# A change to a kernel

A Trainium2 kernel in Tile for eight cores. Each change is traced through the code before it is run; then its result is given, and at the end why.

## The inputs

From the reference program:

~~~python
D_MODEL = 2048
BATCH = 1
SEQ = 512
DEPTH = 1
HEAD_DIM = 128
ATTN_HEADS = 8
ATTN_KV_HEADS = 2
ATTN_WIDTH = ATTN_HEADS * HEAD_DIM
KV_WIDTH = ATTN_KV_HEADS * HEAD_DIM
DN_HEADS = 8
DN_KEY_DIM = 128
DN_VAL_DIM = 128
DN_KEY_WIDTH = DN_HEADS * DN_KEY_DIM
DN_VAL_WIDTH = DN_HEADS * DN_VAL_DIM
MIX_WIDTH = ATTN_WIDTH + DN_VAL_WIDTH
N_DIR = 2
DN_QKV_WIDTH = 2 * DN_KEY_WIDTH + DN_VAL_WIDTH
IN_WIDTH = ATTN_WIDTH + 2 * KV_WIDTH + DN_QKV_WIDTH + DN_VAL_WIDTH + 2 * N_DIR * DN_HEADS
SHORT_CONV = 3
FFN_CONV = 3
D_FF = 5632
GRID_W = 64
ROPE_THETA = 10000.0
Q_BLOCK = 128
DN_CHUNK = 64
NORM_EPS = 1e-6
N_MOD = 6
kernel_name = "hymba_axial_gqa_gated_deltanet_convffn_adaln"
_drawn_inputs = setup_float32
def setup_float32(seed: int = 0) -> dict:
    key = jax.random.key(0)
    ks = jax.random.split(key, 17)
    f32 = jnp.float32
    nrm = lambda k_, shape, s: jax.random.normal(k_, shape, f32) * s
    x = jax.random.normal(ks[0], (BATCH, SEQ, D_MODEL), f32)
    c = jax.random.normal(ks[1], (BATCH, D_MODEL), f32)
    w_ada = nrm(ks[2], (DEPTH, D_MODEL, N_MOD * D_MODEL), D_MODEL ** -0.5)
    b_ada = nrm(ks[3], (DEPTH, N_MOD * D_MODEL), 0.02)
    w_in = nrm(ks[4], (DEPTH, D_MODEL, IN_WIDTH), D_MODEL ** -0.5)
    attn_q_norm = 1.0 + nrm(ks[5], (DEPTH, HEAD_DIM), 0.02)
    attn_k_norm = 1.0 + nrm(ks[6], (DEPTH, HEAD_DIM), 0.02)
    dn_conv_w = nrm(ks[7], (DEPTH, SHORT_CONV, DN_QKV_WIDTH), SHORT_CONV ** -0.5)
    dn_A_log = jnp.log(jax.random.uniform(ks[8], (DEPTH, N_DIR, DN_HEADS), f32, 1.0, 16.0))
    dt = jnp.exp(jax.random.uniform(ks[9], (DEPTH, N_DIR, DN_HEADS), f32,
                                    float(np.log(1e-3)), float(np.log(1e-1))))
    dn_dt_bias = dt + jnp.log(-jnp.expm1(-dt))
    dn_norm_w = 1.0 + nrm(ks[10], (DEPTH, DN_VAL_DIM), 0.02)
    w_out = nrm(ks[11], (DEPTH, MIX_WIDTH, D_MODEL), MIX_WIDTH ** -0.5)
    w_up = nrm(ks[12], (DEPTH, D_MODEL, 2 * D_FF), D_MODEL ** -0.5)
    w_ffn_conv = nrm(ks[13], (DEPTH, FFN_CONV, 2 * D_FF), FFN_CONV ** -0.5)
    b_ffn_conv = nrm(ks[14], (DEPTH, 2 * D_FF), 0.02)
    w_down = nrm(ks[15], (DEPTH, D_FF, D_MODEL), D_FF ** -0.5)
    final_norm = 1.0 + nrm(ks[16], (D_MODEL,), 0.02)
    return {"x": x, "c": c, "w_ada": w_ada, "b_ada": b_ada, "w_in": w_in,
            "attn_q_norm": attn_q_norm, "attn_k_norm": attn_k_norm, "dn_conv_w": dn_conv_w,
            "dn_A_log": dn_A_log, "dn_dt_bias": dn_dt_bias, "dn_norm_w": dn_norm_w,
            "w_out": w_out, "w_up": w_up, "w_ffn_conv": w_ffn_conv, "b_ffn_conv": b_ffn_conv,
            "w_down": w_down, "final_norm": final_norm}
def setup_float32(seed=0):
    import zlib
    import numpy as np
    out = dict(_drawn_inputs(seed))
    spreads = {}
    factors = {'attn_q_norm': 8.0,
     'attn_k_norm': 8.0,
     'dn_norm_w': 7.012,
     'b_ffn_conv': 4.912,
     'final_norm': 2.906}
    for name, (base, spread) in spreads.items():
        noise = np.random.default_rng([zlib.crc32(name.encode()), seed]).standard_normal(out[name].shape)
        drawn = base * np.exp(spread * noise) if base else spread * noise
        out[name] = __import__('jax').numpy.asarray(drawn.astype(out[name].dtype))
    for name, factor in factors.items():
        out[name] = (out[name] * factor).astype(out[name].dtype)
    return out
def setup_inputs():
    return {k: jnp.asarray(v).astype(jnp.bfloat16) for k, v in setup_float32(0).items()}
~~~

## The kernel

This version passes the check below. Parts that the changes do not touch are left out, as marked.

~~~python
import math
import ml_dtypes
import numpy as np
import concourse.bass as bass
from concourse import mybir
AF = mybir.ActivationFunctionType
ALU = mybir.AluOpType
BF = mybir.dt.bfloat16
F32 = mybir.dt.float32
MUL, ADD, SUB, MAX, MIN = ALU.mult, ALU.add, ALU.subtract, ALU.max, ALU.min
P = 128
S = 512
D = 2048
KT = 16
EPS = 1e-6
HD = 128
FW = 704
AW = 1024
KVW = 256
HOFF = KT * 2 * 704 * 2
KB = 1024
UPSEG = ((0, 704, 0), (640, 704, 704), (0, 640, 768))
def upcol(i):
    return i * P if i < 5 else (768 + (i - 5) * P if i < 10 else 640)
def input_shard_spec():
    return {"w_down": (None, ("core_a", "core_b", "hbm"), None)}
def _consts():
    i = np.arange(P)
    k, j = i[:, None], i[None, :]
    blk = 16
    kb, jb = k // blk, j // blk
    c = {}
    c["ident"] = (k == j)
    c["ones"] = np.ones((P, P))
    c["cmF"] = (k > j)
    c["cmB"] = (k < j)
    c["triF"] = (k <= j)
    c["triB"] = (k >= j)
    c["negF"] = np.where(k > j, -30000.0, 0.0)
    c["negB"] = np.where(k < j, -30000.0, 0.0)
    c["bdF"] = (kb == jb) & (k < j)
    c["bdB"] = (kb == jb) & (k > j)
    c["obF"] = kb < jb
    c["obB"] = kb > jb
    rot = np.zeros((P, P))
    for base in (0, 64):
        for a in range(32):
            rot[base + 32 + a, base + a] = -1.0
            rot[base + a, base + 32 + a] = 1.0
    c["rot"] = rot
    c["bsum"] = (k % 16) == (j % 16)
    names = list(c)
    arr = np.concatenate([np.asarray(c[n], np.float32) for n in names], axis=1)
    pos = np.arange(S)
    inv = 10000.0 ** (-np.arange(0, 64, 2, dtype=np.float32) / 64.0)
    ar = (pos // 64).astype(np.float32)[:, None] * inv
    ac = (pos % 64).astype(np.float32)[:, None] * inv
    cosT = np.concatenate([np.cos(ar), np.cos(ar), np.cos(ac), np.cos(ac)], 1).T
    sinT = np.concatenate([np.sin(ar), np.sin(ar), np.sin(ac), np.sin(ac)], 1).T
    sel = np.zeros((P, 2, 32), np.float32)
    for s_ in range(8):
        for q in range(16):
            for e in range(2):
                sel[s_ * 16 + q, e, e * 16 + q] = 1.0
    arr = np.concatenate([arr, cosT, sinT, sel.reshape(P, 64)], axis=1)
    return names, arr.astype(ml_dtypes.bfloat16)
M2K = {"P1": "w1", "Q1": "w2", "OT": "w4", "G1": "w5", "N": "w0", "NT": "w1", "H1": "w2", "NT2": "w3", "N2": "w5",
       "HH": "x0", "zv": "x1", "nw": "x2", "qdec": "x3", "Aq": "x4", "kdec": "x5",
# ... lines 69 to 72 left out
WOFF = {"dk": 84, "dq": 88, "dv": 92, "av": 96, "ak": 100, "aq": 104, "dz": 108, "gt": 112}
SILU, LNEXP = "silu_and_others", "natural_log_exp_and_others"
def kernel(tc, ins, outs):
    nc = tc.nc
    ctx_pools = []
    def pool(name, bufs=1, psum=False):
        g = tc.psum_pool(name=name, bufs=bufs) if psum else tc.sbuf_pool(name=name, bufs=bufs)
        p = g.__enter__()
        ctx_pools.append(g)
        return p
    pid = nc.sync.partition_id()
    vpid = nc.vector.partition_id()
    cst = pool("cst")
    M = pool("M")
# ... lines 87 to 90 left out
    dn = pool("dn")
    PS = {"mm": psA, "t": psB, "h": psH}
    def mt_(name, shape, off, dt=BF):
        return M.tile(shape, dt, name=name, offset=int(off * KB))
    def mm(out, lhsT, rhs, start=True, stop=True):
        return nc.tensor.matmul(out, lhsT, rhs, start=start, stop=stop)
    NOSYNC = mybir.DependencyInfo(mybir.DependencyClass.NoSync, mybir.DependencyReason.DATA)
    table = {"cur": None, "pre": None, "since": []}
    def use_table(need):
        if table["cur"] == need:
            return
        p = nc.scalar.preload_act_table_set(need)
        for i in table["since"]:
            tc.add_manual_dep(p.ins, i.ins.name, NOSYNC, reason="act table order")
        if table["pre"] is not None:
            tc.add_manual_dep(p.ins, table["pre"].ins.name, NOSYNC, reason="act table order")
        table.update(cur=need, pre=p, since=[])
    def act(out, in_, f, **kw):
        need = {AF.Silu: SILU, AF.Exp: LNEXP, AF.Ln: LNEXP}.get(f)
        if need:
            use_table(need)
        i = nc.scalar.activation(out, in_, f, **kw)
        if need:
            tc.add_manual_dep(i.ins, table["pre"].ins.name, NOSYNC, reason="act table order")
            table["since"].append(i)
        return i
    lastld = [None]
    def load(out, in_):
        i = nc.sync.dma_start(out=out, in_=in_)
        if lastld[0] is not None:
            tc.add_manual_dep(i.ins, lastld[0].ins.name, NOSYNC, reason="load order")
        lastld[0] = i
        return i
    def bankf(tag="mm"):
        return PS[tag].tile([P, S], F32, name=tag, tag=tag)
    def bankh(tag="t"):
        return PS[tag].tile([P, 1024], BF, name=tag, tag=tag)
    V = nc.vector
    G = nc.gpsimd
    flip = [0]
    def evac(out, in_):
        flip[0] ^= 1
        if flip[0]:
            V.tensor_copy(out, in_)
        else:
            act(out, in_, AF.Copy)
    use_table(SILU)
    names, arr = _consts()
    NCONST = arr.shape[1]
    cdram = nc.inline_tensor(arr, name="kconsts")
    ctile = cst.tile([P, NCONST], BF, name="ctile")
    C = {n: ctile[:, i * P:(i + 1) * P] for i, n in enumerate(names)}
    o0 = len(names) * P
    cosT = ctile[:, o0:o0 + S]
    sinT = ctile[:, o0 + S:o0 + 2 * S]
    sel = ctile[:, o0 + 2 * S:o0 + 2 * S + 64].rearrange("p (j m) -> p j m", j=2)
    ident = C["ident"]
    bs16 = C["bsum"][:, 0:16]
    GRP = [list(range(8))]
    modr = cst.tile([32, P], F32, name="modr")
    modg = cst.tile([16, P], F32, name="modg")
    mod2r = cst.tile([48, P], F32, name="mod2r")
    x_in = ins["x"]
    crow = cst.tile([KT, P], BF, name="crow")
    load(crow[:], ins["c"][0].rearrange("(k p) -> k p", p=P))
    nc.scalar.dma_start(out=ctile[:], in_=cdram[:, :])
    apid = nc.scalar.partition_id()
    badaR = cst.tile([6, 256], BF, name="badaR")
    nc.scalar.dma_start(out=badaR[:], in_=ins["b_ada"][0].rearrange("(j r c) -> j r c", j=6, r=8)[:, bass.ds(apid, 1), :].squeeze(1))
    xt = mt_("xt", [P, 4, D], 121)
    for t in range(4):
        load(xt[:, t, :], x_in[0, t * P:(t + 1) * P, :])
    wada_v = ins["w_ada"][0].rearrange("(k p) (j r c) -> p k j r c", p=P, j=6, r=8)
    ada_t = {}
    def load_ada(j, off):
        ada_t[j] = mt_(f"ada{j}", [P, KT, 256], off)
        load(ada_t[j][:], wada_v[:, :, j, bass.ds(pid, 1), :].squeeze(2))
    load_ada(1, 137)
    load_ada(0, 145)
# ... lines 170 to 174 left out
    def load_w(name, base, idx, n=P, after=None):
        t = mt_("w_" + name, [P, KT, n], WOFF[name])
        if after is not None:
            V.tensor_copy(t[0:1, 0, 0:1], after)
        load(t[:], win[:, :, bass.ds(idx * n + base, n)] if idx is not None else win[:, :, base:base + n])
        wq[name] = t
    load_w("gt", G0, None, 32)
    load_w("dk", QKV0 + 1024, pid)
    rowsT = cst.tile([P, P], BF, name="rowsT")
    V.memset(rowsT[:], 0.0)
    load(rowsT[0:9, :], ins["dn_conv_w"][0].rearrange("t (a h c) -> (t a) h c", a=3, h=8)[:, bass.ds(pid, 1), :].squeeze(1))
    load(rowsT[9:10, :], ins["attn_q_norm"][0:1, :])
    load(rowsT[10:11, :], ins["attn_k_norm"][0:1, :])
    dtb = cst.tile([P, 16], BF, name="dtb")
    load(dtb[:], ins["dn_dt_bias"].rearrange("a b c -> a (b c)").to_broadcast([P, 16]))
    alog = cst.tile([P, 16], BF, name="alog")
    load(alog[:], ins["dn_A_log"].rearrange("a b c -> a (b c)").to_broadcast([P, 16]))
    identf = cst.tile([P, P], F32, name="identf")
    V.tensor_copy(identf[:], ident)
    cc_g = tc.collective(replica_groups=GRP, shared_outs=[modr[:], modg[:]], sems=2)
    cc = cc_g.__enter__()
    def allgather(cc, dst, src, pat, sem, acq):
        inc = cc.remote_dma_broadcast_einops(dst, src, remote_sem=sem, repeat=pat)
        cc.wait_inc(sem, inc, acquire=[acq])
    def alltoall(cc, dst, src, pat, sem, acq):
        inc = cc.remote_dma_broadcast_einops(dst, src, remote_sem=sem, rearrange=pat)
        cc.wait_inc(sem, inc, acquire=[acq])
    pt = bankh()
    nc.tensor.transpose(pt[:, 0:KT], crow[:], ident[0:KT, 0:KT])
    cT = cst.tile([P, KT], BF, name="cT")
    act(cT[:], pt[:, 0:KT], AF.Silu)
    use_table(LNEXP)
    pt = bankh()
    nc.tensor.transpose(pt[:, 0:6], badaR[:, 0:128], ident[0:6, 0:6])
    nc.tensor.transpose(pt[:, 6:12], badaR[:, 128:256], ident[0:6, 0:6])
    badaT = cst.tile([P, 12], F32, name="badaT")
    V.tensor_copy(badaT[:], pt[:, 0:12])
    bview = badaT[:].rearrange("p (t j) -> p j t", t=2)
    def mod_send(js, nm, recv, sem, tag):
        n = len(js) * 2
        m = cst.tile([P, n], F32, name=nm)
        ps = PS[tag].tile([P, n], F32, name=tag, tag=tag)
        for a, j in enumerate(js):
            for t in range(2):
                for k in range(KT):
                    mm(ps[:, a * 2 + t:a * 2 + t + 1], ada_t[j][:, k, t * P:(t + 1) * P], cT[:, k:k + 1], k == 0, k == KT - 1)
        for a, j in enumerate(js):
            V.tensor_tensor(m[:, a * 2:a * 2 + 2], ps[:, a * 2:a * 2 + 2], bview[:, j, :], ADD)
        ps = PS[tag].tile([n, P], F32, name=tag, tag=tag)
        nc.tensor.transpose(ps[:], m[:], identf[:])
        mt = cst.tile([n, P], F32, name=nm + "t")
        V.tensor_copy(mt[:], ps[:])
        allgather(cc, recv[:], mt[:], "R f p -> S (R f) p", sem, recv[:])
        return mt
    def mod_recv(n, recv, tag):
        ps = PS[tag].tile([P, 8, n], F32, name=tag, tag=tag)
        nc.tensor.transpose(ps[:].rearrange("p r f -> p (r f)"), recv[:], identf[0:8 * n, 0:8 * n])
        return ps
    ss = cst.tile([P, 4], F32, name="ss")
    rx = cst.tile([P, 4], F32, name="rx")
    hn1 = mt_("hn1", [P, KT, S], 0)
    for t in range(4):
        junk = mt_("junk", [P, D], 24)
        if t % 2 == 0:
            act(junk[:], xt[:, t, :], AF.Square, accum_out=ss[:, t:t + 1])
        else:
            junk2 = mt_("junk2", [P, D], 28)
            V.scalar_tensor_tensor(junk2[:], xt[:, t, :], 1.0, xt[:, t, :], MUL, MUL, accum_out=ss[:, t:t + 1])
        act(rx[:, t:t + 1], ss[:, t:t + 1], AF.Ln, scale=1.0 / D, bias=epsc(nc, cst, EPS))
        act(rx[:, t:t + 1], rx[:, t:t + 1], AF.Exp, scale=-0.5)
        V.tensor_scalar(xt[:, t, :], xt[:, t, :], rx[:, t:t + 1], None, MUL)
        for k2 in range(2):
            pt = bankh("mm")
            for u in range(8):
                k = k2 * 8 + u
                nc.tensor.transpose(pt[:, u * P:(u + 1) * P], xt[:, t, k * P:(k + 1) * P], ident)
            evac(hn1[:, k2 * 8:k2 * 8 + 8, t * P:(t + 1) * P], pt[:].rearrange("p (u c) -> p u c", u=8))
    mod1t = mod_send([1, 0], "mod1", modr, cc.sems[0], "t")
    hold = mod1t[0:1, 0:1]
    load_w("dq", QKV0, pid, after=hold)
    load_w("dv", QKV0 + 2048, pid)
    kvh = pid // 4
    load_w("ak", AW, kvh)
    load_w("aq", 0, pid)
    load_w("av", AW + KVW, kvh)
    load_ada(2, 60)
    wout = mt_("wout", [P, 2, D], 113)
    load(wout[:], ins["w_out"][0].rearrange("(u r p) c -> p u r c", u=2, r=8)[:, :, bass.ds(pid, 1), :].squeeze(2))
    load_w("dz", Z0, pid)
    nwb = cst.tile([P, P], BF, name="nwb")
    load(nwb[:], ins["dn_norm_w"][0:1, :].to_broadcast([P, P]))
    xown = mt_("xown", [64, D], 153)
    xv = x_in[0].rearrange("(t r q) c -> t r q c", t=4, r=8)
    for t in range(4):
        load(xown[t * 16:(t + 1) * 16, :], xv[t, bass.ds(pid, 1), :, :].squeeze(0))
    load_ada(4, 36)
    load_ada(3, 44)
    load_ada(5, 52)
    modp = mod_recv(4, modr, "t")
    sc1 = cst.tile([P, KT], F32, name="sc1")
    sh1 = cst.tile([P, KT], F32, name="sh1")
    V.tensor_scalar(sc1[:].rearrange("p (r t) -> p r t", t=2), modp[:, :, 0:2], 1.0, None, ADD)
    V.tensor_copy(sh1[:].rearrange("p (r t) -> p r t", t=2), modp[:, :, 2:4])
    for k in range(KT):
        V.tensor_scalar(hn1[:, k, :], hn1[:, k, :], sc1[:, k:k + 1], sh1[:, k:k + 1], MUL, ADD)
    pt = bankh()
    nc.tensor.transpose(pt[:, 0:P], rowsT[:], ident)
    vec = cst.tile([P, 12], F32, name="vec")
    V.tensor_copy(vec[:], pt[:, 0:12])
    pj = {}
    def proj(n):
        pj[n] = bankf()
        for k in range(KT):
            mm(pj[n][:], wq[n][:, k, :], hn1[:, k, :], k == 0, k == KT - 1)
    def proj_tok(n):
        pp = bankf()
        for t in range(4):
            for k in range(KT):
                mm(pp[:, t * P:(t + 1) * P], hn1[:, k, t * P:(t + 1) * P], wq[n][:, k, :], k == 0, k == KT - 1)
        return pp
    pg = PS["h"].tile([P, 4, 32], F32, name="h", tag="h")
    for t in range(4):
        for k in range(KT):
            mm(pg[:, t, :], hn1[:, k, t * P:(t + 1) * P], wq["gt"][:, k, :], k == 0, k == KT - 1)
    proj("dk")
    y = mt_("gy", [P, 4, 32], 19, F32)
    V.tensor_scalar(y[:, :, 0:16], pg[:, :, 0:16], -1.0, None, MUL)
    V.tensor_tensor(y[:, :, 16:32], pg[:, :, 16:32], dtb[:].unsqueeze(1).to_broadcast([P, 4, 16]), ADD)
    ya = mt_("gya", [P, 4, 32], 19.5, F32)
    V.scalar_tensor_tensor(ya[:], y[:], -1.0, y[:], MUL, MAX)
    expA = dn.tile([P, 16], F32, name="expA")
# ... lines 306 to 312 left out
    beta = dn.tile([P, 2, 4], F32, name="beta")
    gb = dn.tile([P, 2, 4], BF, name="gb")
# ... lines 315 to 317 left out
    gbf = dn.tile([P, 2, 4], F32, name="gbf")
    V.tensor_copy(gbf[:], gb[:])
    def conv_silu(a, n):
        cw_ = [vec[:, i * 3 + a:i * 3 + a + 1] for i in range(3)]
        tmp = wk.tile([P, S], F32, name="ctmp", tag="ctmp", bufs=3)
        act(tmp[:], pj[n][:], AF.Identity, scale=cw_[1])
        V.scalar_tensor_tensor(tmp[:, 1:S], pj[n][:, 0:S - 1], cw_[0], tmp[:, 1:S], MUL, ADD)
        V.scalar_tensor_tensor(tmp[:, 0:S - 1], pj[n][:, 1:S], cw_[2], tmp[:, 0:S - 1], MUL, ADD)
        o = mt_("sl_" + n, [P, S], 16 + a)
        act(o[:], tmp[:], AF.Silu)
        return o
    def l2n(src, name, off, cadd):
        sq = wk.tile([P, S], BF, name="sq", tag="sq", bufs=2)
        V.tensor_tensor(sq[:], src[:], src[:], MUL)
        pn = bankf("t")
        mm(pn[:], C["ones"], sq[:])
        rr = wk.tile([P, S], F32, name="rr", tag="ctmp", bufs=3)
        act(rr[:], pn[:], AF.Ln, bias=epsc(nc, cst, EPS))
        act(rr[:], rr[:], AF.Exp, scale=-0.5, bias=epsc(nc, cst, cadd))
        o = mt_(name, [P, S], off)
        V.tensor_tensor(o[:], src[:], rr[:], MUL)
        return o
    def m2k(nm):
        where, slot = M2K[nm]
        return mt_(nm, [P, 2, 4, P], {"w": 84, "x": 121}[where] + slot * 2)
    DIRS = ("F", "B")
    OTHER = ("B", "F")
    slk = conv_silu(1, "dk")
    kn = l2n(slk, "kn", 90, 0.0)
    pc = PS["h"].tile([P, 16], F32, name="h", tag="h")
# ... lines 348 to 350 left out
    gct = dn.tile([P, 16], F32, name="gct")
    V.tensor_copy(gct[:], pc[:])
    dif = dn.tile([P, 8], F32, name="dif")
    V.tensor_tensor(dif[:], gct[:, 8:16], gct[:, 0:8], SUB)
    egc = dn.tile([P, 24], F32, name="egc")
    act(egc[:, 0:16], gct[:], AF.Exp)
    act(egc[:, 16:24], dif[:], AF.Exp)
    ET = m2k("ET")
# ... lines 359 to 378 left out
    pt = bankh("h")
# ... lines 380 to 395 left out
    kkb = wk.tile([P, S], BF, name="kkb", tag="xg", bufs=2)
# ... lines 397 to 403 left out
    for d in range(2):
        V.tensor_tensor(G1[:, d], idb, P1[:, d], SUB)
        V.tensor_tensor(OT[:, d], kk4, EOT[:, d], MUL)
    def prod(dst, L, Rr, add=None):
        for d in range(2):
            ps = bankf("t")
# ... lines 410 to 423 left out
    pt = bankh("h")
# ... lines 425 to 441 left out
    pt = bankh("h")
# ... lines 443 to 455 left out
    NN = prod(m2k("N"), OT, G8)
    NT = prod(m2k("NT"), G8, OT)
# ... lines 458 to 464 left out
    HH = prod(m2k("HH"), NT4, H2, add=H2)
# ... lines 466 to 468 left out
    for d in range(2):
        ps = bankf("t")
        for n in range(4):
            mm(ps[:, n * P:(n + 1) * P], zk[:, d, n, :], HH[:, d, n, :])
        o = nw[:, d].rearrange("p n c -> p (n c)")
        if d == 0:
            V.tensor_scalar(o, ps[:], -1.0, None, MUL)
        else:
            act(o, ps[:], AF.Copy, scale=-1.0)
    oF = [bankf("h"), bankf("h")]
    st = [None, None]
    stb = [None, None]
    for step in range(4):
        for d in range(2):
            n = step if d == 0 else 3 - step
            c = slice(n * P, (n + 1) * P)
            pv = PS["t"].tile([P, P], F32, name="t", tag="t")
# ... lines 486 to 488 left out
            vn = dn.tile([P, P], BF, name="vn", tag=f"vn{d}", bufs=2)
            V.tensor_scalar(vn[:], pv[:], beta[:, d, n:n + 1], None, MUL)
            if step < 3:
                pss = PS["t"].tile([P, P], F32, name="t", tag="t")
                mm(pss[:], kdec[:, d, n, :], vn[:])
                nst = dn.tile([P, P], F32, name="st", tag=f"st{d}", bufs=2)
                nsb = dn.tile([P, P], BF, name="stb", tag=f"stb{d}", bufs=2)
                if step == 0:
                    V.tensor_copy(nsb[:], pss[:])
                    act(nst[:], pss[:], AF.Copy)
                else:
                    gl = egc[:, 8 + d * 4 + n:8 + d * 4 + n + 1]
                    V.scalar_tensor_tensor(nsb[:], st[d][:], gl, pss[:], MUL, ADD)
# ... lines 502 to 509 left out
    KA = 7
# ... lines 511 to 513 left out
    ffR = cst.tile([4, 2 * FW], BF, name="ffR")
# ... lines 515 to 520 left out
    fnb = cst.tile([32, 1024], BF, name="fnb")
# ... lines 522 to 525 left out
    for n, gi in (("ak", 10), ("aq", 9)):
        proj(n)
        pp = pj[n]
        sq = wk.tile([P, S], BF, name="sq", tag="sq", bufs=2)
        act(sq[:], pp[:], AF.Square)
        xg = wk.tile([P, S], BF, name="xg", tag="xg", bufs=2)
# ... lines 532 to 534 left out
        rr = wk.tile([P, S], F32, name="rr", tag="ctmp", bufs=3)
        act(rr[:], pn[:], AF.Ln, scale=1.0 / HD, bias=epsc(nc, cst, EPS))
        act(rr[:], rr[:], AF.Exp, scale=-0.5)
        pr = bankf()
        mm(pr[:], C["rot"], xg[:])
        t1 = wk.tile([P, S], F32, name="t1", tag="ctmp", bufs=3)
        V.tensor_tensor(t1[:], pr[:], sinT, MUL)
        t2 = wk.tile([P, S], F32, name="t2", tag="ctmp2", bufs=1)
# ... lines 543 to 547 left out
    av = dn.tile([P, 4, P], BF, name="av")
    act(av[:].rearrange("p n c -> p (n c)"), pav[:], AF.Copy)
    Pm = mt_("Pm", [P, 4, S], 70)
    mx = dn.tile([P, 4], F32, name="mx")
    sm = dn.tile([P, 4], F32, name="sm")
    scl = HD ** -0.5
    for t in range(4):
        ps = bankf()
        mm(ps[:], ro["aq"][:, t * P:(t + 1) * P], ro["ak"][:])
        V.reduce_max(mx[:, t:t + 1], ps[:], axis=mybir.AxisListType.X)
        V.tensor_scalar(mx[:, t:t + 1], mx[:, t:t + 1], -scl, None, MUL)
        act(Pm[:, t, :], ps[:], AF.Exp, scale=scl, bias=mx[:, t:t + 1], accum_out=sm[:, t:t + 1])
        V.reciprocal(sm[:, t:t + 1], sm[:, t:t + 1])
        V.tensor_scalar(Pm[:, t, :], Pm[:, t, :], sm[:, t:t + 1], None, MUL)
    PT = mt_("PT", [P, 4, S], 74)
    for k2 in range(2):
        pt = bankh("mm")
        for u in range(2):
            kb = k2 * 2 + u
            for t in range(4):
                nc.tensor.transpose(pt[:, u * S + t * P:u * S + (t + 1) * P], Pm[:, t, kb * P:(kb + 1) * P], ident)
        evac(PT[:, k2 * 2:k2 * 2 + 2, :].rearrange("p a b -> p (a b)"), pt[:])
    po = bankf()
    for kb in range(4):
        mm(po[:], av[:, kb, :], PT[:, kb, :], kb == 0, kb == 3)
    mixT = [cst.tile([P, S], BF, name=f"mixT{i}") for i in range(2)]
    V.tensor_copy(mixT[0][:], po[:])
    pz = proj_tok("dz")
    zs = dn.tile([P, 4, P], BF, name="zs")
    act(zs[:].rearrange("p t c -> p (t c)"), pz[:], AF.Silu)
    G.tensor_tensor(zs[:], zs[:], nwb[:].unsqueeze(1).to_broadcast([P, 4, P]), MUL)
    use_table(LNEXP)
    mod_send([2], "modg1", modg, cc.sems[1], "mm")
    cc_g.__exit__(None, None, None)
    gp = mod_recv(2, modg, "mm")
    gt1h = cst.tile([P, KT], BF, name="gt1h")
    V.tensor_copy(gt1h[:].rearrange("p (r t) -> p r t", t=2), gp[:])
    def row_bcast(dst, col):
        for q in range(4):
            ps = bankf()
            for u in range(4):
                m = q * 4 + u
                mm(ps[:, u * P:(u + 1) * P], col[:, m:m + 1].to_broadcast([P, P]), ident)
            act(dst[:, q * S:(q + 1) * S], ps[:], AF.Copy)
    gt1b = mt_("gt1b", [P, D], 64)
    row_bcast(gt1b, gt1h)
    for u in range(2):
        V.tensor_tensor(wout[:, u, :], wout[:, u, :], gt1b[:], MUL)
    hT = cst.tile([P, KT, 64], F32, name="hT")
    pt = bankh("mm")
    for m in range(KT):
        nc.tensor.transpose(pt[:, m * 64:(m + 1) * 64], xown[:, m * P:(m + 1) * P], ident[0:64, 0:64])
    V.tensor_copy(hT[:].rearrange("p m t -> p (m t)"), pt[:])
    def out_half(i, cc, fin_, dpos, sems, tags):
        for t in range(4):
            dpo = dpos[t % len(dpos)]()
            for q in range(4):
                ps = bankf(tags[q % len(tags)])
                mm(ps[:], mixT[i][:, t * P:(t + 1) * P], wout[:, i, q * S:(q + 1) * S])
                evac(dpo[:, q * S:(q + 1) * S], ps[:])
            alltoall(cc, fin_[t][:], dpo[:], "R (S q) c -> S (R q) c", sems[t], fin_[t][:])
    def out_reduce(fin_, tag):
        ph = [PS[tag].tile([P, 8, 64], F32, name=tag, tag=tag) for _ in range(2)]
        for t in range(4):
            for m in range(KT):
                mm(ph[m // 8][:, m % 8, t * 16:(t + 1) * 16], fin_[t][:, m * P:(m + 1) * P], bs16)
        for g in range(2):
            V.tensor_tensor(hT[:, g * 8:(g + 1) * 8, :], hT[:, g * 8:(g + 1) * 8, :], ph[g][:], ADD)
    finA = [mt_(f"finA{t}", [P, D], 96 + 4 * t) for t in range(4)]
    with tc.collective(replica_groups=GRP, shared_outs=[mod2r[:], *[f[:] for f in finA]], sems=5) as cc:
        out_half(0, cc, finA, [lambda: mt_("dpoA", [P, D], 78), lambda: mt_("dpoA", [P, D], 60)], cc.sems, ("mm",))
        out_reduce(finA, "mm")
        mod_send([4, 3, 5], "mod2", mod2r, cc.sems[4], "mm")
    mod2p = mod_recv(6, mod2r, "mm")
    m2 = cst.tile([P, 3, KT], F32, name="m2")
    V.tensor_copy(m2[:].rearrange("p a (r t) -> p a r t", t=2), mod2p[:].rearrange("p r (a t) -> p a r t", a=3))
    V.tensor_scalar(m2[:, 0, :], m2[:, 0, :], 1.0, None, ADD)
    sc2, sh2 = m2[:, 0, :], m2[:, 1, :]
    gt2h = cst.tile([P, KT], BF, name="gt2h")
    V.tensor_copy(gt2h[:], m2[:, 2, :])
    gt2b = cst.tile([P, D], BF, name="gt2b")
    row_bcast(gt2b, gt2h)
    wupB = mt_("wupB", [P, KT - KA, 2 * FW], 16 + KA * 2.75)
    for lo, hi, o in UPSEG:
        load(wupB[:, :, o:o + hi - lo], wu_v[:, KA:KT, 0 if o == 0 else 1, bass.ds(pid, 1), lo:hi].squeeze(2))
    ffc = cst.tile([P, 11, 4], F32, name="ffc")
    pt = PS["mm"].tile([P, 11, 4], BF, name="mm", tag="mm")
    for i in range(11):
        nc.tensor.transpose(pt[:, i, :], ffR[:, upcol(i):upcol(i) + P], ident[0:4, 0:4])
    V.tensor_copy(ffc[:], pt[:])
    of = wk.tile([P, S], F32, name="of", tag="ctmp", bufs=3)
    act(of[:], oF[0][:], AF.Copy)
    V.tensor_tensor(of[:], of[:], oF[1][:], ADD)
    so = dn.tile([P, 4], F32, name="so")
    sq = wk.tile([P, S], BF, name="sq", tag="sq", bufs=2)
    for t in range(4):
        act(sq[:, t * P:(t + 1) * P], of[:, t * P:(t + 1) * P], AF.Square, accum_out=so[:, t:t + 1])
    act(so[:], so[:], AF.Ln, scale=1.0 / HD, bias=epsc(nc, cst, EPS))
    act(so[:], so[:], AF.Exp, scale=-0.5)
    mixo = dn.tile([P, 4, P], BF, name="mixo")
    for t in range(4):
        V.scalar_tensor_tensor(mixo[:, t, :], of[:, t * P:(t + 1) * P], so[:, t:t + 1], zs[:, t, :], MUL, MUL)
    pt = bankh("t")
    for t in range(4):
        nc.tensor.transpose(pt[:, t * P:(t + 1) * P], mixo[:, t, :], ident)
    V.tensor_copy(mixT[1][:], pt[:, 0:S])
    finD = [mt_(f"finD{t}", [P, D], 84 + 4 * t if t < 3 else 153) for t in range(4)]
    hnr = [mt_(f"hnr{g}", [P, 8, 8, 64], 8 * g) for g in range(2)]
    with tc.collective(replica_groups=GRP, shared_outs=[*[f[:] for f in finD], *[h[:] for h in hnr]], sems=6) as cc:
        out_half(1, cc, finD, [lambda i=i: mt_("dpoD", [P, D], 60 + 4 * i) for i in range(4)], cc.sems, ("t", "mm"))
        out_reduce(finD, "h")
        hsq = mt_("hsq", [P, KT, 64], 133)
        hs = mt_("hs", [P, KT, 64], 135, F32)
        pn = PS["t"].tile([P, 64], F32, name="t", tag="t")
        for g in range(2):
            gs = slice(g * 8, (g + 1) * 8)
            act(hsq[:, gs, :], hT[:, gs, :], AF.Square)
            V.tensor_tensor(hs[:, gs, :], hT[:, gs, :], sc2[:, gs].unsqueeze(2).to_broadcast([P, 8, 64]), MUL)
        for m in range(KT):
            mm(pn[:], C["ones"], hsq[:, m, :], m == 0, m == KT - 1)
        rh = wk.tile([P, 64], F32, name="rh", tag="rh", bufs=1)
        act(rh[:], pn[:], AF.Ln, scale=1.0 / D, bias=epsc(nc, cst, EPS))
        act(rh[:], rh[:], AF.Exp, scale=-0.5)
        for g in range(2):
            gs = slice(g * 8, (g + 1) * 8)
            V.tensor_tensor(hs[:, gs, :], hs[:, gs, :], rh[:].unsqueeze(1).to_broadcast([P, 8, 64]), MUL)
            hn2 = mt_("hn2", [P, 8, 64], 82 + g)
            V.tensor_tensor(hn2[:], hs[:, gs, :], sh2[:, gs].unsqueeze(2).to_broadcast([P, 8, 64]), ADD)
            allgather(cc, hnr[g][:].rearrange("p r k t -> p r (k t)"), hn2[:].rearrange("p k t -> p (k t)"), "R p f -> S p R f", cc.sems[4 + g], hnr[g][:])
    wdn = mt_("wdn", [P, 6, D], 60)
    load(wdn[:, 0:5, :], ins["w_down"][0][0:640, :].rearrange("(k p) c -> p k c", p=P))
    load(wdn[0:64, 5, :], ins["w_down"][0][640:704, :])
    hb = mt_("hb", [P, 4, 8, 2, 16], 127)
    hT5 = hT[:].rearrange("p (e m) (t q) -> p t m e q", e=2, t=4)
    for t in range(4):
        G.tensor_copy(hb[:, t], hT5[:, t])
    gT = mt_("gT", [P, 6, S], 121)
    tagc = [0]
    TAGS = ("mm", "t", "mm", "t", "mm", "t", "h", "h")
    def nbank():
        tg_ = TAGS[tagc[0] % 8]
        tagc[0] += 1
        return bankf(tg_)
    def up_k(ps, i, k):
        o = ps[:].rearrange("p (t r q) -> p t r q", t=4, r=8)
        w = wupA[:, k] if k < KA else wupB[:, k - KA]
        mm(o, w[:, upcol(i):upcol(i) + P], hnr[k // 8][:, :, k % 8, :].rearrange("p r (t q) -> p t r q", t=4), k == 0, k == KT - 1)
    def conv_tile(ps, i):
        w = [ffc[:, i, a:a + 1] for a in range(4)]
        tmp = wk.tile([P, S], F32, name="ctmp", tag="ctmp", bufs=3)
        act(tmp[:], ps[:], AF.Identity, scale=w[1], bias=w[3])
        V.scalar_tensor_tensor(tmp[:, 1:S], ps[:, 0:S - 1], w[0], tmp[:, 1:S], MUL, ADD)
        V.scalar_tensor_tensor(tmp[:, 0:S - 1], ps[:, 1:S], w[2], tmp[:, 0:S - 1], MUL, ADD)
        return tmp
    ups = {}
    first = (0, 5, 10, 1)
# ... lines 704 to 709 left out
    def up_tile(i):
        if i not in ups:
            ups[i] = nbank()
            for k in range(KT):
                up_k(ups[i], i, k)
        return ups[i]
    for i in (0, 10, 1, 2, 3, 4):
        if i == 10:
            tl = conv_tile(up_tile(10), 10)
            sg = wk.tile([P, S], BF, name="sg", tag="sq", bufs=2)
            act(sg[0:64, :], tl[0:64, :], AF.Silu)
            V.tensor_tensor(gT[0:64, 5, :], sg[0:64, :], tl[64:128, :], MUL)
            continue
        tg_ = conv_tile(up_tile(i), i)
        sg = wk.tile([P, S], BF, name="sg", tag="sq", bufs=2)
        act(sg[:], tg_[:], AF.Silu)
        tv_ = conv_tile(up_tile(5 + i), 5 + i)
        V.tensor_tensor(gT[:, i, :], sg[:], tv_[:], MUL)
    use_table(LNEXP)
    fin = [mt_(f"fin{t}", [P, D], 96 + 4 * t) for t in range(4)]
    gat = [mt_(f"gat{t}", [32, 8, 1024], (16, 32, 0, 141)[t]) for t in range(4)]
    with tc.collective(replica_groups=GRP, shared_outs=[*[f[:] for f in fin], *[g_[:] for g_ in gat]], sems=8) as cc:
        def down(t):
            dpo = mt_("dpo", [P, D], 133 + (t % 2) * 4)
            pss = [bankf(("mm", "t", "mm", "t")[q]) for q in range(4)]
            korder = (0, 5, 1, 2, 3, 4)
            for q in range(4):
                for j, k in enumerate(korder):
                    kp = P if k < 5 else 64
                    mm(pss[q][:], gT[0:kp, k, t * P:(t + 1) * P], wdn[0:kp, k, q * S:(q + 1) * S], j == 0, j == 5)
                V.tensor_tensor(dpo[:, q * S:(q + 1) * S], pss[q][:], gt2b[:, q * S:(q + 1) * S], MUL)
            alltoall(cc, fin[t][:], dpo[:], "R (S q) c -> S (R q) c", cc.sems[t], fin[t][:])
        def finish(t):
            s1 = wk.tile([32, 2], F32, name="s1", tag="s1", bufs=2)
            prs = []
            for u in range(2):
                pr = PS["h"].tile([32, S], F32, name="h", tag="h")
                prs.append(pr)
                for m in range(4):
                    mm(pr[:, m * P:(m + 1) * P], hb[:, t, u * 4 + m].rearrange("p e q -> p (e q)"), ident, m == 0, False)
                for e in range(2):
                    mm(pr[:], sel[:, e, :], fin[t][:, e * 1024 + u * S:e * 1024 + (u + 1) * S], False, e == 1)
                jk = wk.tile([32, S], BF, name="jk", tag="jk", bufs=2)
                act(jk[:], pr[:], AF.Square, accum_out=s1[:, u:u + 1])
            sb = wk.tile([32, 4], BF, name="sb", tag="sb", bufs=2)
            V.tensor_copy(sb[:, 0:2], s1[:])
            V.tensor_tensor(sb[:, 2:4], s1[:], sb[:, 0:2], SUB)
            p1 = PS["t"].tile([32, 1], F32, name="t", tag="t")
            for u in range(4):
                mm(p1[:], C["bsum"][0:32, 0:32], sb[:, u:u + 1], u == 0, u == 3)
            r1 = wk.tile([32, 1], F32, name="r1", tag="r1", bufs=2)
            act(r1[:], p1[:], AF.Ln, scale=1.0 / D, bias=epsc(nc, cst, EPS)[0:32, :])
            act(r1[:], r1[:], AF.Exp, scale=-0.5)
            ob = mt_("ob", [32, 1024], 129 + (t % 2) * 2)
            for u in range(2):
                V.scalar_tensor_tensor(ob[:, u * S:(u + 1) * S], prs[u][:], r1[:], fnb[:, u * S:(u + 1) * S], MUL, MUL)
            gt = gat[t][:]
            allgather(cc, gt, ob[:], "R p f -> S p R f", cc.sems[4 + t], gt)
            ov = outs[0][0, t * P:(t + 1) * P, :].rearrange("(r q) (e c) -> e q r c", r=8, e=2)
            for e in range(2):
                eng = nc.sync if e == 0 else nc.scalar
                eng.dma_start(out=ov[e], in_=gat[t][e * 16:(e + 1) * 16])
        down(0)
        down(1)
        finish(0)
        down(2)
        finish(1)
        down(3)
        finish(2)
        finish(3)
    for g in reversed(ctx_pools):
        g.__exit__(None, None, None)
_EPS = {}
def epsc(nc, cst, val):
    key = (id(nc), val)
    if key not in _EPS:
        t = cst.tile([P, 1], F32, name=f"eps{len(_EPS)}")
        nc.vector.memset(t[:], val)
        _EPS[key] = t
    return _EPS[key][:]
~~~

## The check

Each version is built for the chip and then run in the instruction-level simulator with its race detector on. The run must end, and the outputs must be finite and agree with the reference within bounds. A version can fail by a data race, a semaphore race, a deadlock, NaN or inf, wrong values, a read of memory that it has not written, or a refusal by the build. The simulator fills memory that was never written with NaN and refuses most reads of bytes that still belong to an earlier tile. Tile gives a tile its slot at its first write; tiles of one tag take their slots in the order in which the code first writes them, while other ready work may be reordered; a deadlock over slots is found when the kernel is built.

## Change 1, to the kernel above

~~~diff
--- before.py
+++ after.py
@@ -62,7 +62,7 @@
         for q in range(16):
             for e in range(2):
                 sel[s_ * 16 + q, e, e * 16 + q] = 1.0
-    arr = np.concatenate([arr, cosT, sinT, sel.reshape(P, 64)], axis=1)
+    arr = np.concatenate([arr, sel.reshape(P, 64), cosT, sinT], axis=1)
     return names, arr.astype(ml_dtypes.bfloat16)
 M2K = {"P1": "w1", "Q1": "w2", "OT": "w4", "G1": "w5", "N": "w0", "NT": "w1", "H1": "w2", "NT2": "w3", "N2": "w5",
        "HH": "x0", "zv": "x1", "nw": "x2", "qdec": "x3", "Aq": "x4", "kdec": "x5",
@@ -138,13 +138,15 @@
     names, arr = _consts()
     NCONST = arr.shape[1]
     cdram = nc.inline_tensor(arr, name="kconsts")
-    ctile = cst.tile([P, NCONST], BF, name="ctile")
+    ctile = cst.tile([P, len(names) * P + 64], BF, name="ctile")
     C = {n: ctile[:, i * P:(i + 1) * P] for i, n in enumerate(names)}
     o0 = len(names) * P
-    cosT = ctile[:, o0:o0 + S]
-    sinT = ctile[:, o0 + S:o0 + 2 * S]
-    sel = ctile[:, o0 + 2 * S:o0 + 2 * S + 64].rearrange("p (j m) -> p j m", j=2)
-    ident = C["ident"]
+    sel = ctile[:, o0:o0 + 64].rearrange("p (j m) -> p j m", j=2)
+    o1 = o0 + 64
+    rope = cst.tile([P, 2 * S], BF, name="rope")
+    cosT, sinT = rope[:, 0:S], rope[:, S:2 * S]
+    identt = cst.tile([P, P], BF, name="identt")
+    ident = identt[:]
     bs16 = C["bsum"][:, 0:16]
     GRP = [list(range(8))]
     modr = cst.tile([32, P], F32, name="modr")
@@ -153,7 +155,7 @@
     x_in = ins["x"]
     crow = cst.tile([KT, P], BF, name="crow")
     load(crow[:], ins["c"][0].rearrange("(k p) -> k p", p=P))
-    nc.scalar.dma_start(out=ctile[:], in_=cdram[:, :])
+    nc.scalar.dma_start(out=identt[:], in_=cdram[:, 0:P])
     apid = nc.scalar.partition_id()
     badaR = cst.tile([6, 256], BF, name="badaR")
     nc.scalar.dma_start(out=badaR[:], in_=ins["b_ada"][0].rearrange("(j r c) -> j r c", j=6, r=8)[:, bass.ds(apid, 1), :].squeeze(1))
@@ -180,6 +182,7 @@
         wq[name] = t
     load_w("gt", G0, None, 32)
     load_w("dk", QKV0 + 1024, pid)
+    load(ctile[:], cdram[:, 0:o1])
     rowsT = cst.tile([P, P], BF, name="rowsT")
     V.memset(rowsT[:], 0.0)
     load(rowsT[0:9, :], ins["dn_conv_w"][0].rearrange("t (a h c) -> (t a) h c", a=3, h=8)[:, bass.ds(pid, 1), :].squeeze(1))
@@ -191,7 +194,7 @@
     load(alog[:], ins["dn_A_log"].rearrange("a b c -> a (b c)").to_broadcast([P, 16]))
     identf = cst.tile([P, P], F32, name="identf")
     V.tensor_copy(identf[:], ident)
-    cc_g = tc.collective(replica_groups=GRP, shared_outs=[modr[:], modg[:]], sems=2)
+    cc_g = tc.collective(replica_groups=GRP, shared_outs=[modr[:], modg[:], mod2r[:]], sems=3)
     cc = cc_g.__enter__()
     def allgather(cc, dst, src, pat, sem, acq):
         inc = cc.remote_dma_broadcast_einops(dst, src, remote_sem=sem, repeat=pat)
@@ -230,17 +233,17 @@
         ps = PS[tag].tile([P, 8, n], F32, name=tag, tag=tag)
         nc.tensor.transpose(ps[:].rearrange("p r f -> p (r f)"), recv[:], identf[0:8 * n, 0:8 * n])
         return ps
-    ss = cst.tile([P, 4], F32, name="ss")
+    ss = cst.tile([P, 8], F32, name="ss")
     rx = cst.tile([P, 4], F32, name="rx")
     hn1 = mt_("hn1", [P, KT, S], 0)
+    HX = 1152
     for t in range(4):
         junk = mt_("junk", [P, D], 24)
-        if t % 2 == 0:
-            act(junk[:], xt[:, t, :], AF.Square, accum_out=ss[:, t:t + 1])
-        else:
-            junk2 = mt_("junk2", [P, D], 28)
-            V.scalar_tensor_tensor(junk2[:], xt[:, t, :], 1.0, xt[:, t, :], MUL, MUL, accum_out=ss[:, t:t + 1])
-        act(rx[:, t:t + 1], ss[:, t:t + 1], AF.Ln, scale=1.0 / D, bias=epsc(nc, cst, EPS))
+        act(junk[:, 0:HX], xt[:, t, 0:HX], AF.Square, accum_out=ss[:, 2 * t:2 * t + 1])
+        junk2 = mt_("junk2", [P, D], 28)
+        V.scalar_tensor_tensor(junk2[:, HX:D], xt[:, t, HX:D], 1.0, xt[:, t, HX:D], MUL, MUL, accum_out=ss[:, 2 * t + 1:2 * t + 2])
+        V.tensor_tensor(rx[:, t:t + 1], ss[:, 2 * t:2 * t + 1], ss[:, 2 * t + 1:2 * t + 2], ADD)
+        act(rx[:, t:t + 1], rx[:, t:t + 1], AF.Ln, scale=1.0 / D, bias=epsc(nc, cst, EPS))
         act(rx[:, t:t + 1], rx[:, t:t + 1], AF.Exp, scale=-0.5)
         V.tensor_scalar(xt[:, t, :], xt[:, t, :], rx[:, t:t + 1], None, MUL)
         for k2 in range(2):
@@ -254,6 +257,7 @@
     load_w("dq", QKV0, pid, after=hold)
     load_w("dv", QKV0 + 2048, pid)
     kvh = pid // 4
+    load(rope[:], cdram[:, o1:o1 + 2 * S])
     load_w("ak", AW, kvh)
     load_w("aq", 0, pid)
     load_w("av", AW + KVW, kvh)
@@ -263,7 +267,7 @@
     load_w("dz", Z0, pid)
     nwb = cst.tile([P, P], BF, name="nwb")
     load(nwb[:], ins["dn_norm_w"][0:1, :].to_broadcast([P, P]))
-    xown = mt_("xown", [64, D], 153)
+    xown = mt_("xown", [64, D], 64)
     xv = x_in[0].rearrange("(t r q) c -> t r q c", t=4, r=8)
     for t in range(4):
         load(xown[t * 16:(t + 1) * 16, :], xv[t, bass.ds(pid, 1), :, :].squeeze(0))
@@ -276,7 +280,10 @@
     V.tensor_scalar(sc1[:].rearrange("p (r t) -> p r t", t=2), modp[:, :, 0:2], 1.0, None, ADD)
     V.tensor_copy(sh1[:].rearrange("p (r t) -> p r t", t=2), modp[:, :, 2:4])
     for k in range(KT):
-        V.tensor_scalar(hn1[:, k, :], hn1[:, k, :], sc1[:, k:k + 1], sh1[:, k:k + 1], MUL, ADD)
+        if k % 3 == 1:
+            act(hn1[:, k, :], hn1[:, k, :], AF.Identity, scale=sc1[:, k:k + 1], bias=sh1[:, k:k + 1])
+        else:
+            V.tensor_scalar(hn1[:, k, :], hn1[:, k, :], sc1[:, k:k + 1], sh1[:, k:k + 1], MUL, ADD)
     pt = bankh()
     nc.tensor.transpose(pt[:, 0:P], rowsT[:], ident)
     vec = cst.tile([P, 12], F32, name="vec")
@@ -475,6 +482,37 @@
             V.tensor_scalar(o, ps[:], -1.0, None, MUL)
         else:
             act(o, ps[:], AF.Copy, scale=-1.0)
+    hT = cst.tile([P, KT, 64], F32, name="hT")
+    pt = bankh("h")
+    for m in range(KT):
+        nc.tensor.transpose(pt[:, m * 64:(m + 1) * 64], xown[:, m * P:(m + 1) * P], ident[0:64, 0:64])
+    V.tensor_copy(hT[:].rearrange("p m t -> p (m t)"), pt[:])
+    mod_send([2], "modg1", modg, cc.sems[1], "h")
+    gp = mod_recv(2, modg, "h")
+    gt1h = cst.tile([P, KT], BF, name="gt1h")
+    V.tensor_copy(gt1h[:].rearrange("p (r t) -> p r t", t=2), gp[:])
+    def row_bcast(dst, col):
+        for q in range(4):
+            ps = bankf("h")
+            for u in range(4):
+                m = q * 4 + u
+                mm(ps[:, u * P:(u + 1) * P], col[:, m:m + 1].to_broadcast([P, P]), ident)
+            act(dst[:, q * S:(q + 1) * S], ps[:], AF.Copy)
+    gt1b = mt_("gt1b", [P, D], 64)
+    row_bcast(gt1b, gt1h)
+    for u in range(2):
+        V.tensor_tensor(wout[:, u, :], wout[:, u, :], gt1b[:], MUL)
+    mod_send([4, 3, 5], "mod2", mod2r, cc.sems[2], "h")
+    cc_g.__exit__(None, None, None)
+    mod2p = mod_recv(6, mod2r, "h")
+    m2 = cst.tile([P, 3, KT], F32, name="m2")
+    V.tensor_copy(m2[:].rearrange("p a (r t) -> p a r t", t=2), mod2p[:].rearrange("p r (a t) -> p a r t", a=3))
+    V.tensor_scalar(m2[:, 0, :], m2[:, 0, :], 1.0, None, ADD)
+    sc2, sh2 = m2[:, 0, :], m2[:, 1, :]
+    gt2h = cst.tile([P, KT], BF, name="gt2h")
+    V.tensor_copy(gt2h[:], m2[:, 2, :])
+    gt2b = cst.tile([P, D], BF, name="gt2b")
+    row_bcast(gt2b, gt2h)
     oF = [bankf("h"), bankf("h")]
     st = [None, None]
     stb = [None, None]
@@ -577,27 +615,11 @@
     act(zs[:].rearrange("p t c -> p (t c)"), pz[:], AF.Silu)
     G.tensor_tensor(zs[:], zs[:], nwb[:].unsqueeze(1).to_broadcast([P, 4, P]), MUL)
     use_table(LNEXP)
-    mod_send([2], "modg1", modg, cc.sems[1], "mm")
-    cc_g.__exit__(None, None, None)
-    gp = mod_recv(2, modg, "mm")
-    gt1h = cst.tile([P, KT], BF, name="gt1h")
-    V.tensor_copy(gt1h[:].rearrange("p (r t) -> p r t", t=2), gp[:])
-    def row_bcast(dst, col):
-        for q in range(4):
-            ps = bankf()
-            for u in range(4):
-                m = q * 4 + u
-                mm(ps[:, u * P:(u + 1) * P], col[:, m:m + 1].to_broadcast([P, P]), ident)
-            act(dst[:, q * S:(q + 1) * S], ps[:], AF.Copy)
-    gt1b = mt_("gt1b", [P, D], 64)
-    row_bcast(gt1b, gt1h)
-    for u in range(2):
-        V.tensor_tensor(wout[:, u, :], wout[:, u, :], gt1b[:], MUL)
-    hT = cst.tile([P, KT, 64], F32, name="hT")
-    pt = bankh("mm")
-    for m in range(KT):
-        nc.tensor.transpose(pt[:, m * 64:(m + 1) * 64], xown[:, m * P:(m + 1) * P], ident[0:64, 0:64])
-    V.tensor_copy(hT[:].rearrange("p m t -> p (m t)"), pt[:])
+    ffc = cst.tile([P, 11, 4], F32, name="ffc")
+    pt = PS["mm"].tile([P, 11, 4], BF, name="mm", tag="mm")
+    for i in range(11):
+        nc.tensor.transpose(pt[:, i, :], ffR[:, upcol(i):upcol(i) + P], ident[0:4, 0:4])
+    V.tensor_copy(ffc[:], pt[:])
     def out_half(i, cc, fin_, dpos, sems, tags):
         for t in range(4):
             dpo = dpos[t % len(dpos)]()
@@ -614,27 +636,12 @@
         for g in range(2):
             V.tensor_tensor(hT[:, g * 8:(g + 1) * 8, :], hT[:, g * 8:(g + 1) * 8, :], ph[g][:], ADD)
     finA = [mt_(f"finA{t}", [P, D], 96 + 4 * t) for t in range(4)]
-    with tc.collective(replica_groups=GRP, shared_outs=[mod2r[:], *[f[:] for f in finA]], sems=5) as cc:
+    with tc.collective(replica_groups=GRP, shared_outs=[f[:] for f in finA], sems=4) as cc:
         out_half(0, cc, finA, [lambda: mt_("dpoA", [P, D], 78), lambda: mt_("dpoA", [P, D], 60)], cc.sems, ("mm",))
         out_reduce(finA, "mm")
-        mod_send([4, 3, 5], "mod2", mod2r, cc.sems[4], "mm")
-    mod2p = mod_recv(6, mod2r, "mm")
-    m2 = cst.tile([P, 3, KT], F32, name="m2")
-    V.tensor_copy(m2[:].rearrange("p a (r t) -> p a r t", t=2), mod2p[:].rearrange("p r (a t) -> p a r t", a=3))
-    V.tensor_scalar(m2[:, 0, :], m2[:, 0, :], 1.0, None, ADD)
-    sc2, sh2 = m2[:, 0, :], m2[:, 1, :]
-    gt2h = cst.tile([P, KT], BF, name="gt2h")
-    V.tensor_copy(gt2h[:], m2[:, 2, :])
-    gt2b = cst.tile([P, D], BF, name="gt2b")
-    row_bcast(gt2b, gt2h)
     wupB = mt_("wupB", [P, KT - KA, 2 * FW], 16 + KA * 2.75)
     for lo, hi, o in UPSEG:
         load(wupB[:, :, o:o + hi - lo], wu_v[:, KA:KT, 0 if o == 0 else 1, bass.ds(pid, 1), lo:hi].squeeze(2))
-    ffc = cst.tile([P, 11, 4], F32, name="ffc")
-    pt = PS["mm"].tile([P, 11, 4], BF, name="mm", tag="mm")
-    for i in range(11):
-        nc.tensor.transpose(pt[:, i, :], ffR[:, upcol(i):upcol(i) + P], ident[0:4, 0:4])
-    V.tensor_copy(ffc[:], pt[:])
     of = wk.tile([P, S], F32, name="of", tag="ctmp", bufs=3)
     act(of[:], oF[0][:], AF.Copy)
     V.tensor_tensor(of[:], of[:], oF[1][:], ADD)
@@ -677,11 +684,13 @@
     wdn = mt_("wdn", [P, 6, D], 60)
     load(wdn[:, 0:5, :], ins["w_down"][0][0:640, :].rearrange("(k p) c -> p k c", p=P))
     load(wdn[0:64, 5, :], ins["w_down"][0][640:704, :])
+    G.memset(wdn[64:128, 5, :], 0.0)
     hb = mt_("hb", [P, 4, 8, 2, 16], 127)
     hT5 = hT[:].rearrange("p (e m) (t q) -> p t m e q", e=2, t=4)
     for t in range(4):
         G.tensor_copy(hb[:, t], hT5[:, t])
     gT = mt_("gT", [P, 6, S], 121)
+    G.memset(gT[64:128, 5, :], 0.0)
     tagc = [0]
     TAGS = ("mm", "t", "mm", "t", "mm", "t", "h", "h")
     def nbank():
@@ -726,6 +735,8 @@
         tv_ = conv_tile(up_tile(5 + i), 5 + i)
         V.tensor_tensor(gT[:, i, :], sg[:], tv_[:], MUL)
     use_table(LNEXP)
+    for k in (0, 5, 1, 2, 3, 4):
+        V.tensor_tensor(wdn[:, k, :], wdn[:, k, :], gt2b[:], MUL)
     fin = [mt_(f"fin{t}", [P, D], 96 + 4 * t) for t in range(4)]
     gat = [mt_(f"gat{t}", [32, 8, 1024], (16, 32, 0, 141)[t]) for t in range(4)]
     with tc.collective(replica_groups=GRP, shared_outs=[*[f[:] for f in fin], *[g_[:] for g_ in gat]], sems=8) as cc:
@@ -735,15 +746,15 @@
             korder = (0, 5, 1, 2, 3, 4)
             for q in range(4):
                 for j, k in enumerate(korder):
-                    kp = P if k < 5 else 64
-                    mm(pss[q][:], gT[0:kp, k, t * P:(t + 1) * P], wdn[0:kp, k, q * S:(q + 1) * S], j == 0, j == 5)
-                V.tensor_tensor(dpo[:, q * S:(q + 1) * S], pss[q][:], gt2b[:, q * S:(q + 1) * S], MUL)
+                    mm(pss[q][:], gT[:, k, t * P:(t + 1) * P], wdn[:, k, q * S:(q + 1) * S], j == 0, j == 5)
+                evac(dpo[:, q * S:(q + 1) * S], pss[q][:])
             alltoall(cc, fin[t][:], dpo[:], "R (S q) c -> S (R q) c", cc.sems[t], fin[t][:])
         def finish(t):
             s1 = wk.tile([32, 2], F32, name="s1", tag="s1", bufs=2)
             prs = []
             for u in range(2):
-                pr = PS["h"].tile([32, S], F32, name="h", tag="h")
+                htag = "mm" if t == 3 else "h"
+                pr = PS[htag].tile([32, S], F32, name=htag, tag=htag)
                 prs.append(pr)
                 for m in range(4):
                     mm(pr[:, m * P:(m + 1) * P], hb[:, t, u * 4 + m].rearrange("p e q -> p (e q)"), ident, m == 0, False)
@@ -763,6 +774,8 @@
             ob = mt_("ob", [32, 1024], 129 + (t % 2) * 2)
             for u in range(2):
                 V.scalar_tensor_tensor(ob[:, u * S:(u + 1) * S], prs[u][:], r1[:], fnb[:, u * S:(u + 1) * S], MUL, MUL)
+            return ob
+        def gather(t, ob):
             gt = gat[t][:]
             allgather(cc, gt, ob[:], "R p f -> S p R f", cc.sems[4 + t], gt)
             ov = outs[0][0, t * P:(t + 1) * P, :].rearrange("(r q) (e c) -> e q r c", r=8, e=2)
@@ -771,12 +784,16 @@
                 eng.dma_start(out=ov[e], in_=gat[t][e * 16:(e + 1) * 16])
         down(0)
         down(1)
-        finish(0)
+        ob0 = finish(0)
         down(2)
-        finish(1)
+        gather(0, ob0)
+        ob1 = finish(1)
         down(3)
-        finish(2)
-        finish(3)
+        gather(1, ob1)
+        ob2 = finish(2)
+        gather(2, ob2)
+        ob3 = finish(3)
+        gather(3, ob3)
     for g in reversed(ctx_pools):
         g.__exit__(None, None, None)
 _EPS = {}
~~~

### Trace

1. Diff in order.
- `_consts`: the 64 `sel` columns move before `cosT`/`sinT`.
- `ctile` shrinks to 15·128+64 = 1984 columns; `rope` [P,1024] and `identt` [P,P] are new `cst` tiles with their own loads.
- The first collective shares `modr`, `modg`, `mod2r`, with three semaphores.
- `ss` becomes [P,8]; each sum of squares splits at column 1152.
- `xown` moves from offset 153 to 64 in `M`.
- Every `k % 3 == 1` modulation of `hn1` goes to ScalarE.
- `hT`, `mod_send([2])`, `gt1b`, `mod_send([4,3,5])`, `m2`, `gt2b` move before the recurrence, on PSUM tag "h".
- `ffc` moves earlier, on "mm"; the `finA` collective loses `mod2r` and one semaphore.
- `wdn` and `gT` get zeroed upper halves in slice 5; `gt2b` is folded into `wdn`; `down` evacuates plainly.
- `finish(3)` uses "mm"; `gather` splits from `finish`, whose `ob` is sent later.

2. Constants. `names` holds ident, ones, cmF, cmB, triF, triB, negF, negB, bdF, bdB, obF, obB, rot, bsum. That is 14, not 15, so `o0` = 1792 and `o1` = 1856; this corrects the 1984 of step 1. `cdram[:, 0:o1]` fills exactly `ctile`, and `o1:o1+1024` fills `rope` with cos then sin. `identt` gets columns 0:128, which is "ident". `ctile` loses 2048 bytes per partition, `rope` takes 2048 and `identt` 256, so growth is small. All three loads precede their readers in the code, and the tiles are tracked.

3. RMS split. For t=0, ScalarE writes `ss[:,0]` over 0:1152 and VectorE writes `ss[:,1]` over 1152:2048; at t=3 the columns are 6 and 7. The add writes `rx[:, t]`, which then goes to Ln and Exp. The unwritten parts of `junk` and `junk2` are never read. Every column is covered once.

4. ScalarE modulation: `scale=sc1[:, k:k + 1], bias=sh1[:, k:k + 1]` are [P,1] F32 pointers, and the Trainium skill (ScalarE: Activation LUTs) gives func(scale·in+bias). k = 1, 4, 7, 10, 13 go there; the result is the same affine.

5. `xown` at 64. What else lives there? `xown` is [64, 2048] BF, 4096 bytes, so it spans 64 to 68 KiB. `load_ada(2, 60)` stands unchanged before it: `mt_(f"ada{j}", [P, KT, 256], off)` is 16·256·2 = 8192 bytes, spanning 60 to 68 KiB. The whole of `xown` lies over the upper half of `ada2`, on partitions 0 to 63. `gt1b` at 64 also covers the range but comes later. At the old offset 153, `xown` ended at 157, clear of `ada2`.

6. Is `ada2` finished before `xown` is written? The only reader of `ada_t[2]` is `mod_send([2], "modg1", modg, cc.sems[1], "h")`, through `mm(ps[...], ada_t[j][:, k, t * P:(t + 1) * P], ...)`. It now stands far below `load(xown[t * 16:(t + 1) * 16, :], ...)`. A tile is released after all its accessors, so the first write of `xown` must wait for all 32 of these matmuls. Waiting alone is not a cycle: those matmuls need `cT`, the `ada2` data and a slot of tag "h".

7. Can those matmuls run before `xown` exists? The new block writes, in code order:
`pt = bankh("h")`, then 16 transposes `nc.tensor.transpose(pt[:, m * 64:(m + 1) * 64], xown[:, m * P:(m + 1) * P], ...)`, then `mod_send([2], ..., "h")` with `ps = PS[tag].tile([P, n], ...)`.
Both PSUM tiles have tag "h", and tiles of one tag are first written in code order. So the first matmul into `ps` comes after the first transpose into `pt`. That transpose reads `xown[:, 0:128]`, which needs all four row loads (t=0 rows 0:16, up to t=3 rows 48:64).
The ring is: `xown` load → release of `ada2` → `mod_send([2])` matmuls → first write of their "h" tile → first write of `pt` → transpose of `xown` → `xown` load. More "h" slots do not break it, since order of first write is what binds.

8. Could reordering open the ring? Other ready work may move, but neither end is ready: the load lacks its bytes and the matmuls lack their turn on "h". `load` also chains later loads by NoSync edges, so `load_ada(4, 36)`, 3 and 5 are held behind `xown` too. In the old code `xown` lay clear of `ada2`, so the relative order of transposes and `mod_send([2])` did not matter. No printed line moves `ada2` or reads it earlier. The partly left out `prod` and its neighbours cannot remove the reader in `mod_send`.

9. Remaining moves. `mod_send([4, 3, 5])` has n = 6, giving 48 rows after the 8-way gather, matching `mod2r` [48,P]; it uses `cc.sems[2]` of three. `modr`, `modg`, `mod2r` have one semaphore each. The `finA` collective uses sems 0 to 3 of 4. `oF` takes two "h" banks only after this block, so the earlier "h" tiles can drain.

10. Down projection. `G.memset(wdn[64:128, 5, :], 0.0)` and the `gT` memset give finite zeros in the rows a full 128-row matmul reads; both are SBUF, legal for GpSimd. Multiplying `wdn` columns by `gt2b` before the sum equals multiplying the result, apart from bf16 rounding. `gt2b` has all partitions written by `row_bcast`. All six k slices are scaled once, after the loads.

11. `finish`/`gather`. `ob` alternates 129 and 131, 2 KiB each. `ob2` at 129 follows `gather(0, ob0)`, and `ob3` at 131 follows `gather(1, ob1)`, so their releases lie earlier in the code. `finish(3)` holds two "mm" tiles after `down(3)` has evacuated its own. No second ring shows there.

12. Weighing. The later arithmetic appears sound, so the deciding fault is step 7: `xown` lies on `ada2`, while `ada2`'s sole reader is queued on tag "h" behind the tile that consumes `xown`. The ring does not depend on timing, and slot deadlocks are found at build, before any data could go wrong. The expected outcome is a deadlock over slots when the kernel is built.

Verdict before the run: it deadlocks (chance of passing: 8 in 100).

### Result

The version deadlocked.

~~~text
concourse.bass_interp.DeadlockException: Deadlock detected!
Tile xown_382 (needed by I-383, InstDMACopy from kernel.py::119) is waiting for a slot of tag 'offset=65536 bytes=4096 bufs=1 align_bytes=32' of pool 'M' (bufs=1); live tiles on the bytes of that tag's free slots: ada2_374.
Tile gT_1927 (needed by I-1928, InstMemset from kernel.py::693) is waiting for a slot of tag 'offset=123904 bytes=6144 bufs=1 align_bytes=32' of pool 'M' (bufs=1); live tiles on the bytes of that tag's free slots: HH_919, nw_960, zv_934.
Tile vn_1256 (needed by I-1257, InstTensorScalarPtr from kernel.py::528) is waiting for a slot of tag 'vn0' of pool 'dn' (bufs=2); all of that tag's slots are held by vn_1207, vn_1230.
If the tiles on a line above must be live at the same time, raise bufs= for their tag or give some of them another tag.
If tiles on the same bytes must be live at the same time, give one of them other bytes, for example with offset= or a larger ring window.
Core 0, ins I-384, InstDMACopy from kernel.py::119 deadlocked waiting for instruction I-383, InstDMACopy from kernel.py::119 to start in instruction I-384
Core 0, ins I-385, InstDMACopy from kernel.py::119 deadlocked waiting for instruction I-384, InstDMACopy from kernel.py::119 to start in instruction I-385
Core 0, ins I-975, InstMatmult from kernel.py::488 deadlocked waiting for instruction I-385, InstDMACopy from kernel.py::119 to complete in instruction I-975
Core 0, ins I-975, InstMatmult from kernel.py::488 deadlocked waiting for instruction I-386, InstDMACopy from kernel.py::119 to complete in instruction I-975
Core 0, ins I-975, InstMatmult from kernel.py::488 deadlocked waiting for instruction I-384, InstDMACopy from kernels/t
~~~

## Why change 1 failed

Another version passed the same check. Against the failing version:

~~~diff
--- before.py
+++ after.py
@@ -267,7 +267,7 @@
     load_w("dz", Z0, pid)
     nwb = cst.tile([P, P], BF, name="nwb")
     load(nwb[:], ins["dn_norm_w"][0:1, :].to_broadcast([P, P]))
-    xown = mt_("xown", [64, D], 64)
+    xown = mt_("xown", [64, D], 80)
     xv = x_in[0].rearrange("(t r q) c -> t r q c", t=4, r=8)
     for t in range(4):
         load(xown[t * 16:(t + 1) * 16, :], xv[t, bass.ds(pid, 1), :, :].squeeze(0))
@@ -498,7 +498,7 @@
                 m = q * 4 + u
                 mm(ps[:, u * P:(u + 1) * P], col[:, m:m + 1].to_broadcast([P, P]), ident)
             act(dst[:, q * S:(q + 1) * S], ps[:], AF.Copy)
-    gt1b = mt_("gt1b", [P, D], 64)
+    gt1b = mt_("gt1b", [P, D], 68)
     row_bcast(gt1b, gt1h)
     for u in range(2):
         V.tensor_tensor(wout[:, u, :], wout[:, u, :], gt1b[:], MUL)
~~~

The cause is `xown = mt_("xown", [64, D], 64)`. It covers 64 to 68 KiB, and `load_ada(2, 60)` holds 16·256·2 = 8192 bytes, 60 to 68 KiB. The message agrees: `xown_382` waits at offset 65536 for live `ada2_374`.

The only reader of `ada2` is `mod_send([2], "modg1", modg, cc.sems[1], "h")`. Change 1 put the `xown` transposes before it, into `pt = bankh("h")`. The rule, a stated property of Tile, is that tiles of one tag are first written in code order. So the `mod_send` tile waits for `pt`, the transposes into `pt` wait for the `xown` loads, the loads wait for `ada2` to be released, and `ada2` waits for the `mod_send` matmuls. I-975 waiting for I-384, I-385 and I-386 to complete is likely the first of those transposes.

The lines about `gT_1927` and `vn_1256` are likely consequences: both come later in the code and depend on work behind the stuck "h" tiles.

In the passing kernel `xown` lay at 153, just past `ada0` (145 to 153), and `mod_send([2])` stood before the transposes. The repair puts `xown` at 80 to 84 KiB, clear of `ada2`. That removes the edge from load to release, a cure, not a silenced check.

On a chip. The build stops while the instructions are being ordered, so no program exists and nothing reaches a chip.

The trace in hindsight. The forecast was right. Step 7 decided it, building on the overlap in step 5 and the release in step 6; the message confirms the pair `xown` and `ada2`.

Step 1 is false in "15·128+64 = 1984 columns": there are 14 names, so 14·128+64 = 1856, as step 2 corrects. Step 8 is false in "No printed line moves `ada2` or reads it earlier": the diff moves its reader `mod_send([2])` up; what holds is that no reader precedes the `xown` transposes.

The trace named no second fault. The passing version keeps the split norm, the zeroed halves, the scaled `wdn` and the late `gather`, so its pass supports closing steps 3, 4 and 9 to 11. The left-out pool depths did not matter to step 7.

To carry over. When a buffer is given bytes that another tile holds, find that tile's last reader and check that it does not queue, through a shared tag's order of first writes, behind a consumer of the new buffer.
